# A change to a kernel

A Trainium2 kernel in raw Bass. Each change is traced through the code before it is run; then its result is given, and at the end why.

## The inputs

From the reference program:

~~~python
D_MODEL = 1024
BATCH = 1
SEQ = 1024
DEPTH = 1
DEC_BATCH = 8
DEC_SEQ = 8
PAST_LEN = 512
PAGE_SIZE = 128
DA_HEADS = 4
DA_HD = 64
DA_VD = 2 * DA_HD
DA_WIDTH = DA_HEADS * DA_VD
DA_QK = DA_HEADS * 2 * DA_HD
RW_HEADS = 8
RW_HD = 64
RW_WIDTH = RW_HEADS * RW_HD
RW_W_RANK = 64
RW_A_RANK = 64
RW_G_RANK = 128
RW_PROJ = 3 * RW_WIDTH + RW_W_RANK + RW_A_RANK + RW_G_RANK
RW_GN_EPS = 64e-5
MIX_WIDTH = DA_WIDTH + RW_WIDTH
IN_PROJ = 2 * DA_QK + DA_WIDTH + RW_PROJ
PEER_HEADS = 8
PEER_NKEYS = 128
PEER_EXPERTS = PEER_NKEYS * PEER_NKEYS
PEER_KD = 128
PEER_TOPK = 16
PEER_CHUNK = 128
ROPE_THETA = 10000.0
Q_BLOCK = 128
NORM_EPS = 1e-6
NEG_INF = -1e30
kernel_name = 'hybrid_diffattn_rwkv7_peer_step'
~~~

The reference program's inputs, by name, type and shape:

~~~text
x_prompt: float32 [1, 1024, 1024]
x_sample: float32 [8, 8, 1024]
cache_k: float32 [1, 40, 128, 4, 128]
cache_v: float32 [1, 40, 128, 4, 128]
state_wkv: float32 [1, 8, 8, 64, 64]
state_shift: float32 [1, 8, 1792]
page_table: int32 [8, 4]
attn_norm: float32 [1, 1024]
w_in: float32 [1, 1024, 3328]
w_out: float32 [1, 1024, 1024]
da_lambda_q1: float32 [1, 64]
da_lambda_k1: float32 [1, 64]
da_lambda_q2: float32 [1, 64]
da_lambda_k2: float32 [1, 64]
da_subln: float32 [1, 128]
rw_mu: float32 [1, 1792]
rw_w0: float32 [1, 512]
rw_w_up: float32 [1, 64, 512]
rw_a0: float32 [1, 512]
rw_a_up: float32 [1, 64, 512]
rw_g_up: float32 [1, 128, 512]
rw_k_k: float32 [1, 512]
rw_k_a: float32 [1, 512]
rw_r_k: float32 [1, 8, 64]
rw_ln_w: float32 [1, 512]
rw_ln_b: float32 [1, 512]
ffn_norm: float32 [1, 1024]
peer_wq: float32 [1, 1024, 2048]
peer_sub_keys: float32 [1, 8, 2, 128, 128]
peer_u: float32 [1, 16384, 1024]
peer_v: float32 [1, 16384, 1024]
final_norm: float32 [1024]
~~~

## The kernel

This version passes the check below. Parts that the changes do not touch are left out, as marked.

~~~python
from contextlib import ExitStack
import numpy as np
import concourse.bass as bass
from concourse import mybir
F32 = mybir.dt.float32
U32 = mybir.dt.uint32
I32 = mybir.dt.int32
ALU = mybir.AluOpType
ACT = mybir.ActivationFunctionType
AX_X = mybir.AxisListType.X
P = 128
D = 1024
# ... lines 13 to 23 left out
HD = 64
# ... lines 25 to 36 left out
PH = 8
NK = 128
TOPK = 16
# ... lines 40 to 78 left out
LAST = NT - 1
# ... lines 80 to 82 left out
NJ = P // 8
QUART = D // 4
PER = NJ * PH
# ... lines 86 to 112 left out
ACT_LAG, SUM_LAG = 2, 3
# ... lines 114 to 135 left out
def pulls():
    plan = []
    for t, items in enumerate(DURING):
        costs = costs_of(items)
        total, spent, i = sum(costs), 0.0, 0
        length = PER if t < len(DURING) - 1 else PER + LAST_OP_BY
# ... lines 142 to 148 left out
    return plan + [0] * (LAST * PER - len(plan))
# ... lines 150 to 156 left out
def peer(nc, T):
# ... lines 158 to 170 left out
    def begin(t):
        return min(t * PER, TOTAL)
# ... lines 173 to 176 left out
    def run(slot, stage):
# ... lines 178 to 188 left out
        for n in range(TOTAL):
            t, k = n // PER, n % PER
# ... lines 191 to 221 left out
    with ExitStack() as ctx:
# ... lines 223 to 249 left out
        part = m.sb("part", [P, 2, 2, TOPK], U32)
# ... lines 251 to 282 left out
        with ExitStack() as early:
# ... lines 284 to 289 left out
            ip_turn = e.sb("turn", [P, 2, 512])
# ... lines 291 to 419 left out
        psO = m.ps("psO", [P, 4, QUART])
# ... lines 421 to 431 left out
        f = sems("fg", """hn_in y_in gy_in pick_ready hnR_done hnR_ready gl_ready dotted gelu_done Z_ready v_used out_taken
# ... lines 433 to 465 left out
        def _(sp):
# ... lines 467 to 477 left out
            def project(tiles):
# ... lines 479 to 494 left out
                for u in range(NG * len(tiles) + 1):
# ... lines 496 to 503 left out
                    if u:
# ... lines 505 to 511 left out
                        else:
                            sp.wait_ge(ip["copied"], copied_of(g_ + 1))
                            at_ = slice((n - NV) * IG, (n - NV) * IG + cn)
# ... lines 515 to 655 left out
                        sp.wait_ge(op["summed"], 2 * t + 2)
                        load_wk(0)
                        load_wk(1)
                    if k == 15:
                        sp.wait_ge(op["added"], t + 1)
                        sp.dma_start(T["h"][rows(t, R), :], op_h[0:R]).then_inc(op["h_stored"], 16)
                    if k == 17:
                        sp.wait_ge(op["hn_ready"], t + 1)
                        sp.dma_start(hn_rows[rows(t, R), :], op_hn[0:R]).then_inc(op["hn_stored"], 16)
                    if k in (21, 24):
                        sp.wait_ge(op["scores_done"], NC * t + (k - 18) // 3)
                        load_wk((k - 21) // 3 + 2)
                    if k == 25 and t < LAST:
                        sp.wait_ge(op["hn_turned"], 2 * t + 2)
                        sp.wait_ge(op["h_stored"], 16 * (t + 1))
                        sp.wait_ge(op["hn_stored"], 16 * (t + 1))
                        load_p(t + 1)
                    yield
            def topk(t):
                for _ in range(TOPK_STEPS):
                    yield
            def load_hn(t):
                R = rows_of(t)
                sp.wait_ge(op["hn_stored"], 16 * (t + 1))
                if t:
                    sp.wait_ge(f["hnR_done"], 2 * NJ * t)
                sp.dma_start(hn[0:R, :], hn_rows[rows(t, R), :]).then_inc(f["hn_in"], 16)
            def load_gy(t):
                sp.wait_ge(c["gate_turned"], t + 1)
                for x in range(4):
                    sp.dma_start(gy[32 * x:32 * x + 32, :],
                                 T["final_norm"][x * QUART:(x + 1) * QUART].partition_broadcast(32)).then_inc(f["gy_in"], 16)
            def load_y(t):
                n = 4 if t < LAST else 2
                sp.wait_ge(op["h_stored"], 16 * (t + 1))
                for x, src in enumerate(quarters(T["h"], t)):
                    sp.dma_start(y[32 * x:32 * x + 32, 0:n, :], src).then_inc(f["y_in"], 16)
            def store_y(t):
                n = 4 if t < LAST else 2
                sp.wait_ge(f["y_ready"], t + 1)
                for x, dst in enumerate(quarters(T["y_all"], t)):
                    sp.dma_start(dst, y[32 * x:32 * x + 32, 0:n, :]).then_inc(f["y_stored"], 16)
            def slot(n):
                t, k = n // PER, n % PER
                if n == 0:
                    project_stored(passes[-1])
                    for i in range(2):
                        sp.wait_ge(wk_stored[i], 16 * PH)
                    load_hn(0)
# ... lines 705 to 711 stand in the diff
                    load_y(t)
                if t < LAST and k == 118:
                    load_hn(t + 1)
            run(slot, {"ip": project, "wk": fold_keys, "tm": mix_in_time, "at": attend, "op": project_out, "topk": topk})
            store_y(LAST)
            sp.wait_ge(f["y_stored"], 64 * NT)
            sp.wait_ge(s["state_stored"], 32)
        @block.gpsimd
        def _(pool):
            nc.gpsimd.memset(eps[:, 0:1], EPS).then_inc(set_up, 1)
            nc.gpsimd.memset(eps[:, 1:2], GN_EPS).then_inc(set_up, 1)
            nc.gpsimd.memset(Z[:], 0.0).then_inc(set_up, 1)
            nc.gpsimd.memset(Sp[:], 0.0).then_inc(set_up, 1)
            nc.gpsimd.memset(state[:], 0.0).then_inc(set_up, 1)
            nc.gpsimd.memset(wa_0[:], 0.0).then_inc(set_up, 1)
            nc.gpsimd.memset(ones[:], 1.0).then_inc(set_up, 1)
            def project(tiles):
                for _ in range(steps_of(("ip", tiles))):
                    yield
            def fold_keys(_):
                for _ in range(WK_STEPS):
                    yield
            def mix_in_time(t):
                for _ in TM_LABELS:
                    yield
            def project_out(t):
                for _ in range(OP_STEPS):
                    yield
            def attend(t):
                if t < LAST:
                    for _ in range(AT_STEPS):
                        yield
                    return
                def pages_of(dst, src, sem, b):
                    for n in range(NPAGE):
                        pool.indirect_dma_start(dst[b % 2][:, n, :], None, T[src], bass.IndirectOffsetOnAxis(
                            ap=pidx[:, b * NPAGE + n:b * NPAGE + n + 1], axis=0)).then_inc(sem[b % 2], 16)
                for k in range(SB_LEAD):
                    if k == SB_LEAD - 1:
                        pool.wait_ge(at["pidx_ready"], 1)
                        pool.wait_ge(s["state_stored"], 32)
                        for b in range(2):
                            pages_of(kp, "cache_k", kp_in, b)
                            pages_of(vp, "cache_v", vp_in, b)
                    yield
                for k in range(SB_STEPS * (SB - 1) + SB_LONG):
                    for b in range(SB):
                        if k - SB_STEPS * b == 9 and b + 2 < SB:
                            pool.wait_ge(at["kp_turned"], 2 * b + 2)
# ... lines 761 to 770 left out
            def slot(n):
# ... lines 772 to 778 left out
                if n == begin(t):
                    pool.wait_ge(c["idx_ready"], t + 1)
                if n >= NBUF:
                    pool.wait_ge(f["v_used"], n - NBUF + 1)
# ... lines 783 to 786 left out
        def _(pe):
# ... lines 788 to 854 left out
            def from_state(n, pr, cp, bank, smp):
# ... lines 856 to 859 left out
                for i in range(2):
                    hp = slice(64 * i, 64 * i + 64)
# ... lines 862 to 865 left out
            def mix_in_time(t):
                if t == 0:
                    pe.wait_ge(tm_const_in, 16 * TM_CONSTS_IN)
                for t in (t,):
                    R, smp = rows_of(t), int(t == LAST)
                    G = 1 if smp else 2
                    NL = SLEVELS if smp else LEVELS
                    for k in TM_LABELS:
# ... lines 874 to 878 left out
                        if k == 10:
                            pe.wait_ge(s["act_part"], NA * t + LO_COPIED)
                            for n in range(2):
                                half = slice(64 * n, 64 * n + 64)
# ... lines 883 to 906 left out
                        if k in (22, 23):
                            n = k - 22
                            pe.wait_ge(s["copied"], 4 * t + 4)
                            for h in range(RH):
                                hp = slice(64 * (h % 2), 64 * (h % 2) + 64)
                                for cc in range(G):
                                    tok = slice(cc * CH, (cc + 1) * CH)
# ... lines 914 to 917 left out
                        if k == 25:
                            pe.wait_ge(s["ml_ready"], LEVELS * t + 1)
                            pe.wait_ge(s["masked"], 2 * t + 2)
                            square(0, R, G, eye, s["x_done"])
                        lv = (k - 27) // 4 + 1
                        if 27 <= k < 47 and lv < NL:
                            if (k - 27) % 4 == 0:
                                pe.wait_ge(s["t_ready"], LEVELS * t + lv)
                                pe.wait_ge(s["ml_ready"], LEVELS * t + lv + 1)
                                square(lv, R, G, Tn, s["x_done"])
                            if (k - 27) % 4 == 2:
                                pe.wait_ge(s["x_copied"], (LEVELS - 1) * t + lv)
                                for h in range(RH):
                                    for cc in range(G):
                                        cp, bank, col = slice(cc * CH, (cc + 1) * CH), h // 4, h % 4 * CH
# ... lines 933 to 939 left out
                        if 48 <= k < 48 + 6 * G:
                            u = 2 * t + cc
                            cp = slice(cc * CH, (cc + 1) * CH)
# ... lines 943 to 959 left out
                            if kc == 4:
# ... lines 961 to 963 left out
                                for h in range(RH):
                                    if h % 2 == 0:
                                        from_state(1, h // 2, cp, 1, smp)
                                    hc = slice(h * CH, (h + 1) * CH)
# ... lines 968 to 972 left out
                                if not smp:
                                    for h in range(RH):
                                        hp = slice(64 * (h % 2), 64 * (h % 2) + 64)
                                        hc = slice(h * CH, (h + 1) * CH)
# ... lines 977 to 980 left out
                        if smp and k in (55, 57, 59, 61):
                            part, n = (k - 55) // 4, (k - 55) // 2 % 2
                            cp = slice(0, CH)
                            pe.wait_ge(s["big_ready"], (k - 55) // 2 + 1)
                            pe.wait_ge(s["y_centered"], t + 1)
                            for h in range(4 * part, 4 * part + 4):
                                hp = slice(64 * (h % 2), 64 * (h % 2) + 64)
# ... lines 988 to 992 left out
            def square(lv, R, G, right, done):
                for h in range(RH):
                    for cc in range(G):
                        cp = slice(cc * CH, (cc + 1) * CH)
# ... lines 997 to 1000 left out
            def attend(t):
# ... lines 1002 to 1004 left out
                for t in (t,):
                    n = (t + 1) * P
                    for k in range(AT_STEPS):
# ... lines 1008 to 1016 left out
                        if 7 <= k < 39:
                            if kh == 0:
                                pe.wait_ge(at["copied"], 2 * t + 2)
                                pe.wait_ge(at["o_copied"], u)
                                for cc in range(2):
                                    part = slice(cc * HD, (cc + 1) * HD)
                                    for k0 in range(0, n, 512):
                                        kn = min(512, n - k0)
                                        last = nc.tensor.matmul(B[:, 2 * cc + k0 // 512, 0:kn], qT[part, h, :],
                                                                kT[part, h, k0:k0 + kn], start=True, stop=True)
# ... lines 1027 to 1126 left out
                        if n0 == 6:
                            last.then_inc(op["summed"], 1)
                    if k == 17:
                        pe.wait_ge(op["hn_ready"], t + 1)
                        for n in range(KD):
                            last = nc.tensor.transpose(B[:, n // 4, n % 4 * P:n % 4 * P + R], op_hn[0:R, n * P:(n + 1) * P],
                                                       ident[0:R, 0:R])
                            if n % 4 == 3:
                                last.then_inc(op["hn_turned"], 1)
                    if 19 <= k < 19 + 3 * NC and (k - 19) % 3 < 2:
                        n_, q_ = (k - 19) // 3, (k - 19) % 3
                        if q_ == 0:
                            pe.wait_ge(op["hnT"], 2 * t + 2)
                            pe.wait_ge(wk_in[n_ % 2], 16 * (2 * t + n_ // 2 + 1))
                        for n in range(4 * q_, 4 * q_ + 4):
                            last = nc.tensor.matmul(B[0:R, n_, :], mix[:].rearrange("p (k t) -> p k t", k=KD)[:, n, 0:R],
                                                    wkr[:, n_ % 2, :, n, :], start=(n == 0), stop=(n == KD - 1))
                        if q_ == 1:
                            last.then_inc(op["scores_done"], 1)
                    yield
            def topk(t):
                for k in range(TOPK_STEPS):
                    if k == TOPK_STEPS - 3:
                        pe.wait_ge(c["idxE_ready"], t + 1)
                        pe.wait_ge(f["y_root"], max(t - 1, 0))
                        for h in range(PH):
                            last = nc.tensor.matmul(psW[:, h * NJ:(h + 1) * NJ], spread[:, h].rearrange("p i k -> p (i k)"),
                                                    by8[:], start=True, stop=True)
                        last.then_inc(c["idx_turned"], 1)
                    if k == TOPK_STEPS - 2:
                        pe.wait_ge(c["idx_ready"], t + 1)
                        pe.wait_ge(c["gateE_ready"], t + 1)
                        for h in range(PH):
                            last = nc.tensor.matmul(psW[:, PER + h * NJ:PER + (h + 1) * NJ],
                                                    spread[:, h].rearrange("p i k -> p (i k)"), by8[:], start=True, stop=True)
                        last.then_inc(c["gate_turned"], 1)
                    yield
            def repeat_hn(g_, half):
                t, j, _ = slots[g_ * PH]
                if half == 0:
                    pe.wait_ge(f["hn_in"], 16 * (t + 1))
                    pe.wait_ge(f["pick_ready"], g_ + 1)
                pe.wait_ge(f["hnR_ready"], 2 * g_ + half)
                nc.tensor.matmul(psH[:], pick[:].rearrange("p i k -> p (i k)"),
                                 hn[:, half * 512:(half + 1) * 512], start=True, stop=True).then_inc(f["hnR_done"], 1)
            def sum_y(t):
                pe.wait_ge(f["y_squared"], 4 * (t + 1))
                pe.wait_ge(c["gate_ready"], min(t + 2, NT))
                nc.tensor.matmul(psW[:, 0:4], mod32[:].rearrange("p x r -> p (x r)"), st[:, 4:8],
# ... lines 1176 to 1185 stand in the diff
                                            start=(turn == 0 and h == 0), stop=False, skip_group_check=True)
                last.then_inc(f["v_used"], 1)
            def slot(n):
                t, j, h = slots[n]
                if n == 0:
                    repeat_hn(0, 0)
                    repeat_hn(0, 1)
                if h in (2, 5) and n - h + PH < TOTAL:
# ... lines 1194 to 1200 stand in the diff
                v_sum(n)
            sum_y(LAST)
        @block.scalar
        def _(act):
            act.wait_ge(set_up, 7)
            def project(tiles):
                base = units_before(tiles)
                for i, t in enumerate(tiles):
                    yield
                    act.wait_ge(ip_x_in[t % 2], 16 * (t // 2 + 1))
                    if i == 0 and base:
                        act.wait_ge(ip["rotated"], rotated_of(base))
                    nc.scalar.activation(ip_turn[:].rearrange("p a b -> p (a b)"), ip_xs[t % 2], ACT.Square, accum_out=ip_r[:, 0, t:t + 1]
                                         ).then_inc(ip["summed"], 1)
                    act.wait_ge(ip["summed"], t + 1)
                    nc.scalar.activation(ip_r[:, 1, t:t + 1], ip_r[:, 0, t:t + 1], ACT.Sqrt, bias=eps[:, 0:1],
                                         scale=1.0 / D).then_inc(ip["squared"], 1)
                    yield
                    yield
                for u in range(NG * len(tiles) + 1):
                    if u:
                        g_ = base + u - 1
                        t, n = ip_units[g_]
                        if n >= NQ:
                            act.wait_ge(ip["done"], g_ + 1)
                            act.wait_ge(ip_stored[g_ % 2], stored_of(g_, g_ % 2))
                            act.wait_ge(ip["scaled"], t + 1)
                            nc.scalar.activation(ip_o[:, g_ % 2, 0, 0:cols_of(n)], ipB[:, g_ % 3, 0:cols_of(n)], ACT.Copy,
                                                 scale=ip_r[:, 2, t:t + 1]).then_inc(ip["copied"], 1)
                    if base == 0 and u == NG:
                        act.wait_ge(at["lam_dots"], 1)
                        nc.scalar.activation(lam[:, 0:2], lam[:, 2:4], ACT.Exp).then_inc(at["lam_exp"], 1)
                    yield
                    yield
            def fold_keys(_):
                for k in range(WK_STEPS):
                    u = k - 1
                    if 0 <= u < len(wk_units) and wk_units[u][2] == 0:
                        what, c_, _ = wk_units[u]
                        act.wait_ge(wk["done"], u + 1)
                        if what == "T":
                            nc.scalar.activation(wqT[:, c_ % 2, 0:512], ipB[:, u % 3, :], ACT.Copy).then_inc(wk_out[0], 1)
                        else:
                            act.wait_ge(wk_stored[c_ % 2], 16 * (c_ // 2))
                            nc.scalar.activation(wkc[:, c_ % 2, 0:4, :], ipB[:, u % 3, :].rearrange("p (k n) -> p k n", k=4),
                                                 ACT.Copy).then_inc(wk_out[0], 1)
                    yield
            def mix_in_time(t):
                for t in (t,):
                    R, smp = rows_of(t), int(t == LAST)
                    G = 1 if smp else 2
                    NL = SLEVELS if smp else LEVELS
                    for k in TM_LABELS:
# ... lines 1254 to 1301 left out
                        if 48 <= k < 48 + 6 * G:
                            u = 2 * t + cc
                            cp = slice(cc * CH, (cc + 1) * CH)
# ... lines 1305 to 1381 left out
                        square(LAST, SROWS)
                    if k == 2:
                        root(LAST, SROWS)
                    yield
            def project_out(t):
                R = rows_of(t)
                for k in range(OP_STEPS):
                    if k == 5:
                        for half in range(2):
                            act.wait_ge(op["turned"], 2 * t + half + 1)
                            nc.scalar.activation(op_mT[:, 4 * half:4 * half + 4, 0:R],
                                                 B[:, half, :].rearrange("p (k t) -> p k t", k=4)[:, :, 0:R],
                                                 ACT.Copy).then_inc(op["copied"], 1)
                    if k == 15:
                        act.wait_ge(op["added"], t + 1)
                        nc.scalar.activation(op_hn[0:R], op_h[0:R], ACT.Square, accum_out=st[0:R, 16:17]
                                             ).then_inc(op["squared"], 1)
                        act.wait_ge(op["squared"], t + 1)
                        nc.scalar.activation(st[0:R, 17:18], st[0:R, 16:17], ACT.Sqrt, bias=eps[0:R, 0:1],
                                             scale=1.0 / D).then_inc(op["root"], 1)
                    if k == 18:
                        for half in range(2):
                            act.wait_ge(op["hn_turned"], 2 * t + half + 1)
                            nc.scalar.activation(mix[:].rearrange("p (k t) -> p k t", k=KD)[:, 4 * half:4 * half + 4, 0:R],
                                                 B[:, half, :].rearrange("p (k t) -> p k t", k=4)[:, :, 0:R],
                                                 ACT.Copy).then_inc(op["hnT"], 1)
                    if k >= 21 and k % 3 == 0 and (k - 21) // 3 < NC:
                        n_ = (k - 21) // 3
                        act.wait_ge(op["scores_done"], NC * t + n_ + 1)
                        if t:
                            act.wait_ge(c["sc_read"], PH * (t - 1) + 2 * n_ + 2)
                        nc.scalar.activation(scores[0:R, 2 * n_:2 * n_ + 2, :].rearrange("p h n -> p (h n)"), B[0:R, n_, :],
                                             ACT.Copy).then_inc(op["sc_copied"], 1)
                    yield
            def topk(t):
                for k in range(TOPK_STEPS):
                    if k == TOPK_STEPS - 5:
                        act.wait_ge(c["below_ready"], t + 1)
                        nc.scalar.activation(best[:], best[:], ACT.Exp).then_inc(c["exp_done"], 1)
                    yield
            def make_pick(g_):
                j = slots[g_ * PH][1]
                act.wait_ge(f["hnR_done"], 2 * g_)
                nc.scalar.activation(pick[:], ident[:, 8 * j:8 * j + 8].unsqueeze(2).broadcast_to([P, 8, TOPK]),
                                     ACT.Copy).then_inc(f["pick_ready"], 1)
            def repeat_hn(g_, half):
                act.wait_ge(f["hnR_done"], 2 * g_ + half + 1)
                if g_ >= 2 and half == 0:
                    act.wait_ge(f["dotted"], (g_ - 1) * PH)
# ... lines 1431 to 1437 stand in the diff
                                         ).then_inc(f["y_squared"], 1)
            def root_y(t):
                act.wait_ge(f["y_summed"], t + 1)
                nc.scalar.activation(st[:, 8:12], psW[:, 0:4], ACT.Sqrt, bias=eps[:, 0:1],
                                     scale=1.0 / D).then_inc(f["y_root"], 1)
            def gate(n):
                col, h = n % NBUF, slots[n][2]
                act.wait_ge(f["dotted"], n + 1)
                nc.scalar.activation(gelu[:, col:col + 1], dot[:, col:col + 1], ACT.Gelu_apprx_tanh).then_inc(f["gelu_done"], 1)
                if h == 0:
                    act.wait_ge(f["gl_ready"], n // PH + 1)
                act.wait_ge(f["gelu_done"], n + 1)
                if n >= NZ:
                    act.wait_ge(f["v_used"], n - NZ + 1)
                nc.scalar.activation(Z[:, n % NZ, 24:32], gl[:, n // PH % 2, h, :], ACT.Copy,
                                     scale=gelu[:, col:col + 1]).then_inc(f["Z_ready"], 1)
            def slot(n):
                t, j, h = slots[n]
                if n == 0:
                    act.wait_ge(const_in, 16 * CONSTS_IN)
                    make_pick(0)
                    repeat_hn(0, 0)
                    repeat_hn(0, 1)
                if n - h + PH < TOTAL:
                    if h == 0:
                        make_pick(n // PH + 1)
                    if h in (4, 7):
# ... lines 1465 to 1473 stand in the diff
            for n in range(TOTAL - ACT_LAG, TOTAL):
                gate(n)
            norm_y(LAST)
            root_y(LAST)
        @block.vector
        def _(dve):
            dve.wait_ge(set_up, 7)
            dve.wait_ge(first_in, 16 * FIRST_IN)
            chain = Chain(dve, dve_chain)
            def constants():
                dve.wait_ge(const_in, 16 * CONSTS_IN)
                nc.vector.reduce_sum(mod8[:], ident[:].rearrange("p (j i) -> p i j", i=8), axis=AX_X)
                nc.vector.reduce_sum(by8[:], ident[:].rearrange("p (j i) -> p j i", i=8), axis=AX_X)
                for x in range(4):
                    nc.vector.reduce_sum(mod32[:, x, :], ident[:].rearrange("p (x r) -> p r x", r=32), axis=AX_X)
                chain(nc.vector.reduce_sum(lane[:], ident[:].rearrange("p (i k) -> p i k", i=8), axis=AX_X))
                for i in range(2):
                    nc.vector.tensor_tensor_reduce(lam_pr[:, i, :], lam_in[:, 2 * i, :], lam_in[:, 2 * i + 1, :], 1.0,
                                                   0.0, ALU.mult, ALU.add, lam[:, 2 + i:3 + i])
                nc.vector.memset(hst[:], 0.0).then_inc(at["lam_dots"], 1)
                dve.wait_ge(at["lam_exp"], 1)
                chain(nc.vector.tensor_tensor(lam[:, 2:3], lam[:, 1:2], lam[:, 0:1], ALU.subtract))
                chain(nc.vector.tensor_scalar(lam[:, 3:4], lam[:, 2:3], LAM0, None, ALU.subtract))
            def project(tiles):
                base = units_before(tiles)
                for i, t in enumerate(tiles):
                    yield
                    yield
                    for half in range(2):
                        dve.wait_ge(ip["turned"], 2 * t + half + 1)
                        if i == 0 and base:
                            dve.wait_ge(ip["done"], base)
                        if i == 0 and base >= wk_base:
                            for n in range(2):
                                dve.wait_ge(wk_stored[n], 16 * PH)
                        nc.vector.tensor_tensor(ip_xT[:, i, 4 * half:4 * half + 4, :],
                                                ipB[:, half, :].rearrange("p (k t) -> p k t", k=4),
                                                ip_g[:, 4 * half:4 * half + 4].unsqueeze(2).broadcast_to([P, 4, P]),
                                                ALU.mult).then_inc(ip["xT"], 1)
                    dve.wait_ge(ip["squared"], t + 1)
                    dve.wait_ge(ip["rope_in"], 16 * (t + 1))
                    chain(nc.vector.reciprocal(ip_r[:, 2, t:t + 1], ip_r[:, 1, t:t + 1]))
                    nc.vector.tensor_scalar(ip_rope[:, i].rearrange("p a d -> p (a d)"), ip_rope[:, i].rearrange("p a d -> p (a d)"),
                                            ip_r[:, 2, t:t + 1], None, ALU.mult).then_inc(ip["scaled"], 1)
                    yield
                for u in range(NG * len(tiles) + 1):
                    if u:
                        g_ = base + u - 1
                        t, n = ip_units[g_]
                        if n < NQ:
# ... lines 1524 to 1537 left out
                            nc.vector.tensor_tensor(ip_o[:, g_ % 2, 0, :], ip_turn[:, 0, :], ip_turn[:, 1, :], ALU.add
# ... lines 1539 to 1571 left out
            def mix_in_time(t):
                if t == 0:
                    dve.wait_ge(tm_const_in, 16 * TM_CONSTS_IN)
                for t in (t,):
                    R, smp = rows_of(t), int(t == LAST)
                    G = 1 if smp else 2
# ... lines 1578 to 1584 left out
                    for k in TM_LABELS:
                        if k == 3:
# ... lines 1587 to 1591 left out
                            nc.vector.tensor_tensor(ps[0:R], ps[0:R], p[0:R], ALU.add).then_inc(s["dve_part"], 1)
# ... lines 1593 to 1605 left out
                        if k == 14:
# ... lines 1607 to 1609 left out
                            chain(nc.vector.scalar_tensor_tensor(k2[0:R], k2[0:R], 1.0, ps[0:R, W:2 * W], ALU.add, ALU.mult))
# ... lines 1611 to 1658 left out
                        if not smp:
                            if k == 47:
                                scale_state(t, 0)
                            if k in (53, 59):
# ... lines 1663 to 1665 left out
                                for i in range(2):
                                    half = slice(64 * i, 64 * i + 64)
                                    last = nc.vector.tensor_tensor(state[half], Sp[half, :, i, :], B[half, 0, 0:NPAIR * RD].rearrange(
                                        "p (n i) -> p n i", n=NPAIR), ALU.add)
# ... lines 1670 to 1675 left out
                        else:
# ... lines 1677 to 1705 left out
                            if k == 62:
                                dve.wait_ge(s["st_done"], 2 * t + 4)
                                for pr in range(NPAIR):
                                    last = nc.vector.tensor_tensor(sstate[:, pr], sstate[:, pr], B[:, pr, :].rearrange(
                                        "p (b i) -> p b i", b=SB), ALU.add)
# ... lines 1711 to 1715 left out
                        if k == (53 if smp else 60):
                            dve.wait_ge(s["yy_done"], 2 * t + G)
                            yp = heads(B[0:R, 1, :])
                            if smp:
                                yp = heads(yc[0:R])
                                chain(nc.vector.tensor_copy(yc[0:R], B[0:R, 1, :]))
                                chain(nc.vector.tensor_tensor(yp[:, 1::2, :], yp[:, 1::2, :], B[0:R, 0, 256:512].rearrange(
                                    "p (h d) -> p h d", h=NPAIR), ALU.add))
# ... lines 1724 to 1727 left out
                        if k == 61:
                            dve.wait_ge(op["scores_done"], NC * t)
                            chain(nc.vector.tensor_tensor(heads(mix[0:R, RW:2 * RW]), heads(v), over(hs[0:R, 6, :], R), ALU.mult))
                            chain(nc.vector.tensor_tensor(mix[0:R, RW:2 * RW], mix[0:R, RW:2 * RW], vec["ln_b"][0:R], ALU.add))
# ... lines 1732 to 1734 left out
                        if k == 64:
# ... lines 1736 to 1739 left out
                            chain(nc.vector.tensor_tensor(mix[0:R, RW:2 * RW], mix[0:R, RW:2 * RW], yc[0:R], ALU.add))
                            nc.vector.tensor_tensor(mix[0:R, RW:2 * RW], mix[0:R, RW:2 * RW], g[0:R], ALU.mult).then_inc(s["out_ready"], 1)
                        yield
            def scale_state(t, cc):
                for i in range(2):
                    half = slice(64 * i, 64 * i + 64)
# ... lines 1746 to 1749 left out
            def attend(t):
# ... lines 1751 to 1753 left out
                for t in (t,):
                    n = (t + 1) * P
                    for k in range(AT_STEPS):
# ... lines 1757 to 1766 left out
                        if 7 <= k < 39:
                            if kh == 1:
                                for cc in range(2):
                                    dve.wait_ge(at["scored"], 2 * u + cc + 1)
                                    sc_ = B[:, 2 * cc:2 * cc + 2, :].rearrange("p b k -> p (b k)")
                                    chain(nc.vector.tensor_tensor(sc_[:, n - P:n], sc_[:, n - P:n], causal[:], ALU.add))
# ... lines 1773 to 1775 left out
                            if kh == 3:
# ... lines 1777 to 1780 left out
                                nc.vector.scalar_tensor_tensor(prob[:, 0, 0:n], prob[:, 0, 0:n], inv[:, 0:1], prob[:, 1, 0:n],
                                                               ALU.mult, ALU.add).then_inc(at["A_ready"], 1)
# ... lines 1783 to 1799 left out
            def attend_sample():
                for k in range(SB_LEAD):
                    if k == 4:
# ... lines 1803 to 1805 left out
                        nc.vector.tensor_scalar(pidx[:], pagef[:], float(PAGE), prow[:, 0:1], ALU.mult,
                                                ALU.add).then_inc(at["pidx_ready"], 1)
                        chain(nc.vector.scalar_tensor_tensor(coefl[:], coef[:, 1:2], lam[:, 3:4], coef[:, 0:1], ALU.mult,
                                                                ALU.add))
# ... lines 1810 to 1815 left out
                for k in range(SB_STEPS * (SB - 1) + SB_LONG):
                    if k == 0:
                        dve.wait_ge(at["turned"], 2 * NT)
                        for cc in range(2):
                            for h in range(H):
                                part_ = slice(cc * HD, (cc + 1) * HD)
# ... lines 1822 to 1825 left out
                    for b in range(SB):
                        kb = k - SB_STEPS * b
                        if kb == 5:
                            dve.wait_ge(at["scored"], 2 * PT * H + b + 1)
                            chain(nc.vector.tensor_tensor(B[:, 3, 0:ST], B[:, 3, 0:ST], new_mask[:], ALU.add))
# ... lines 1831 to 1834 left out
                        if kb == 7:
                            dve.wait_ge(at["exp_done"], 2 * PT * H + b + 1)
                            chain(nc.vector.tensor_tensor(inv[:, 0:1], sums[:, 0:1], sums[:, 1:2], ALU.add))
# ... lines 1838 to 1851 left out
            def project_out(t):
                R = rows_of(t)
                for k in range(OP_STEPS):
                    if k == 14:
                        dve.wait_ge(op["summed"], 2 * t + 2)
                        dve.wait_ge(op["h_in"], 16 * (t + 1))
                        nc.vector.tensor_tensor(op_h[0:R], op_h[0:R], B[0:R, 2:4, :].rearrange("p b n -> p (b n)"),
                                                ALU.add).then_inc(op["added"], 1)
# ... lines 1860 to 1866 left out
            def topk(t):
# ... lines 1868 to 1882 left out
                def pairs(h):
                    chain(nc.vector.tensor_copy(topf[:], topi[:]))
                    chain(nc.vector.tensor_tensor(cand[:], top[:, 0].unsqueeze(3).broadcast_to([P, 2, TOPK, TOPK]),
                                                  top[:, 1].unsqueeze(2).broadcast_to([P, 2, TOPK, TOPK]), ALU.add))
# ... lines 1887 to 1893 left out
                def places(h):
                    nc.vector.tensor_scalar(part[:, 0], besti[:], 4, None, ALU.logical_shift_right)
                    chain(nc.vector.tensor_scalar(part[:, 1], besti[:], 15, None, ALU.bitwise_and))
                    chain(nc.vector.tensor_copy(partf[:], part[:]))
# ... lines 1898 to 1902 left out
                    chain(last)
                def numbers(h):
                    for cc in range(2):
                        last = nc.vector.tensor_tensor(hit[:, 2 * cc:2 * cc + 2], hit[:, 2 * cc:2 * cc + 2],
                                                       topf[:, cc].unsqueeze(2).broadcast_to([P, 2, TOPK, TOPK]), ALU.mult)
                    chain(last)
                    chain(nc.vector.reduce_sum(row[:].rearrange("p c i k -> p (c i k)"),
                                               hit[:].rearrange("p c k a -> p (c k) a"), axis=AX_X))
                    nc.vector.scalar_tensor_tensor(ef[:, h:h + 2, :], row[:, 0], float(NK), row[:, 1], ALU.mult,
                                                   ALU.add).then_inc(c["best_read"], 1)
                    dve.wait_ge(c["best_read"], PH // 2 * t + h // 2 + 1)
                for h in range(0, PH, 2):
                    for i in range(2):
                        for cc in range(2):
                            top_of(h + i, i, cc)
                            yield
                    if h == 0:
                        dve.wait_ge(c["gate_turned"], t)
                        dve.wait_ge(f["y_ready"], max(t - 1, 0))
                    pairs(h)
                    select(h, 0)
                    yield
                    select(h + 1, 1)
                    yield
                    places(h)
                    yield
                    numbers(h)
                    yield
                chain(nc.vector.tensor_copy(most[:], best[:, :, 0:1]))
                nc.vector.tensor_tensor(best[:], best[:], most[:].broadcast_to([P, PH, TOPK]),
                                        ALU.subtract).then_inc(c["below_ready"], 1)
                yield
                yield
                nc.vector.tensor_tensor(spread[:], ef[:].unsqueeze(2).broadcast_to([P, PH, 8, TOPK]),
                                        mod8[:].unsqueeze(1).unsqueeze(3).broadcast_to([P, PH, 8, TOPK]),
                                        ALU.mult).then_inc(c["idxE_ready"], 1)
                dve.wait_ge(c["exp_done"], t + 1)
                chain(nc.vector.reduce_sum(sm[:, 0, :], best[:], axis=AX_X))
                chain(nc.vector.reciprocal(sm[:, 1, :], sm[:, 0, :]))
                chain(nc.vector.tensor_tensor(best[:], best[:], sm[:, 1, :].unsqueeze(2).broadcast_to([P, PH, TOPK]), ALU.mult))
                yield
                yield
                dve.wait_ge(c["idx_turned"], t + 1)
                nc.vector.tensor_copy(idx[:, t % 2, :], psW[:, 0:PER]).then_inc(c["idx_ready"], 1)
                nc.vector.tensor_tensor(spread[:], best[:].unsqueeze(2).broadcast_to([P, PH, 8, TOPK]),
                                        mod8[:].unsqueeze(1).unsqueeze(3).broadcast_to([P, PH, 8, TOPK]),
                                        ALU.mult).then_inc(c["gateE_ready"], 1)
                yield
                dve.wait_ge(c["gate_turned"], t + 1)
# ... lines 1952 to 1962 stand in the diff
                dve.wait_ge(f["gy_in"], 64 * min(t + 1, LAST))
                chain(nc.vector.reciprocal(st[:, 12:16], st[:, 8:12]))
                for i in range(n):
                    last = nc.vector.scalar_tensor_tensor(y[:, i, :], y[:, i, :], st[:, 12 + i:13 + i], gy[:], ALU.mult,
                                                          ALU.mult)
                last.then_inc(f["y_ready"], 1)
            def spread_gate(g_):
                t, j, _ = slots[g_ * PH]
                if g_ >= 2:
                    dve.wait_ge(f["Z_ready"], (g_ - 1) * PH)
                dve.wait_ge(c["gate_ready"], t + 1)
                nc.vector.tensor_tensor(gl[:, g_ % 2], gateT[:, t % 2, :, j:j + 1].broadcast_to([P, PH, 8]),
                                        lane[:].unsqueeze(1).broadcast_to([P, PH, 8]), ALU.mult).then_inc(f["gl_ready"], 1)
            def slot(n):
                t, j, h = slots[n]
                b = n % NBUF
                if n == 0:
# ... lines 1980 to 1996 stand in the diff
    x[:SEQ] = np.asarray(inputs["x_prompt"]).reshape(SEQ, D)
    x[SEQ:SEQ + SROWS] = np.asarray(inputs["x_sample"]).reshape(SROWS, D)
    a = {"x": x}
    for name in ("cache_k", "cache_v"):
        c = np.asarray(inputs[name])
        a[name] = np.ascontiguousarray(c.reshape(-1, H * VD))
    for name in ("attn_norm", "w_in", "w_out", "da_lambda_q1", "da_lambda_k1", "da_lambda_q2", "da_lambda_k2",
                 "da_subln", "rw_mu", "rw_w0", "rw_w_up", "rw_a0", "rw_a_up", "rw_g_up", "rw_k_k", "rw_k_a",
                 "rw_ln_w", "rw_ln_b", "ffn_norm", "peer_wq"):
        a[name] = np.ascontiguousarray(np.asarray(inputs[name])[0])
    for name in ("attn_norm",):
        a[name] = np.ascontiguousarray(a[name].reshape(KD, P).T)
    a["final_norm"] = np.ascontiguousarray(inputs["final_norm"])
    a["rw_r_k"] = np.ascontiguousarray(np.asarray(inputs["rw_r_k"]).reshape(RW))
    a["sub_keys"] = np.ascontiguousarray(np.asarray(inputs["peer_sub_keys"])[0].transpose(3, 0, 1, 2))
    a["experts"] = np.concatenate([np.asarray(inputs["peer_u"])[0], np.asarray(inputs["peer_v"])[0]], axis=1)
    a["page_table"] = np.ascontiguousarray(np.asarray(inputs["page_table"]).reshape(1, SB * NPAGE).astype(np.int32))
    s = np.asarray(inputs["state_wkv"])[0]
    a["state"] = np.ascontiguousarray(s.reshape(SB, RH // 2, 2, RD, RD).transpose(2, 4, 1, 0, 3).reshape(P, RH // 2, SB, RD))
    diag = np.zeros((P, RH // 2, SB, 2, RD), np.float32)
    for i in range(2):
        diag[i * RD:(i + 1) * RD, :, :, i] = a["state"][i * RD:(i + 1) * RD]
    a["state_diag"] = diag
    a["shift"] = np.ascontiguousarray(np.asarray(inputs["state_shift"])[0])
    a["ident"] = np.eye(P, dtype=np.float32)
    a["iota16"] = np.arange(TOPK, dtype=np.float32)
    at = np.arange(P)
    a["causal"] = np.where(at[None, :] <= at[:, None], 0.0, NEG).astype(np.float32)
    step, use = at % ST, at % 32 < 16
    a["new_mask"] = np.where(np.arange(ST)[None, :] <= step[:, None], 0.0, NEG).astype(np.float32)
    a["coef"] = np.stack([at % 32 < 8, use & (at % 32 >= 8)], axis=1).astype(np.float32)
    a["pick"] = (use[:, None] & ((at // 32 * ST + step)[:, None] == np.arange(4 * ST)[None, :])).astype(np.float32)
    a["prow"] = at[:, None].astype(np.float32)
    s_, t_ = at[:, None], at[None, :]
    same = s_ // CH == t_ // CH
    a["eye"] = np.concatenate([np.eye(CH)] * 2).astype(np.float32)
    a["cum_p"] = (same * ((s_ <= t_).astype(np.float32) - (s_ % CH < CH // 2))).astype(np.float32)
    a["cum_s"] = ((s_ // ST == t_ // ST) & (s_ <= t_)).astype(np.float32)
    quarter = at // (CH // 2)
    a["tot_p"] = (quarter[:, None] == np.arange(4)[None, :]).astype(np.float32)
    a["tot_s"] = (at[:, None] // ST == np.arange(SB)[None, :]).astype(np.float32)
    sc, tc = at[:, None] % CH, np.arange(CH)[None, :]
    a["tri_p"] = np.stack([sc < tc, sc <= tc], axis=1).astype(np.float32)
    one = sc // ST == tc // ST
    a["tri_s"] = np.stack([one & (sc < tc), one & (sc <= tc)], axis=1).astype(np.float32)
    a["levels"] = np.stack([(sc >> (n + 1) == tc >> (n + 1)) & (sc >> n & 1 == 0) & (tc >> n & 1 == 1)
                            for n in range(6)], axis=1).astype(np.float32)
    a["seq_of"] = np.broadcast_to((np.arange(CH)[None, :] // ST == np.arange(SB)[:, None])[None], (P, SB, CH)).astype(np.float32)
# ... lines 2045 to 2086 left out
~~~

## The check

Each version is built for the chip and then run in the instruction-level simulator with its race detector on. The run must end, and the outputs must be finite and agree with the reference within bounds. A version can fail by a data race, a semaphore race, a deadlock, NaN or inf, wrong values, a read of memory that it has not written, or a refusal by the build. The simulator fills memory that was never written with NaN and refuses most reads of bytes that still belong to an earlier tile.

## Change 1, to the kernel above

~~~diff
--- before.py
+++ after.py
@@ -705,7 +705,7 @@
                     load_y(0)
                 if t and k == 4:
                     load_gy(t)
-                if t and k == 20:
+                if t and k == 22:
                     store_y(t - 1)
                 if t and k == 32:
                     sp.wait_ge(f["y_stored"], 64 * t)
@@ -1176,10 +1176,10 @@
                                  start=True, stop=True).then_inc(f["y_summed"], 1)
             def v_sum(n):
                 t, j, h = slots[n]
-                if n == begin(t):
-                    pe.wait_ge(f["out_taken"], t)
+                turn = j % 4
+                if t and j % 8 == 0 and h == 0:
+                    pe.wait_ge(f["out_taken"], 2 * (t - 1) + j // 8 + 1)
                 pe.wait_ge(f["Z_ready"], n + 1)
-                turn = j % 4
                 for x in range(4):
                     last = nc.tensor.matmul(psO[32 * x:32 * x + 32, j // 4, :], Z[:, n % NZ, 24 - 8 * turn:56 - 8 * turn],
                                             buf[n % NBUF][:, D + x * QUART:D + (x + 1) * QUART],
@@ -1194,7 +1194,7 @@
                     repeat_hn(n // PH + 1, (h - 2) // 3)
                 if n >= SUM_LAG:
                     v_sum(n - SUM_LAG)
-                if t and n == begin(t) + 8:
+                if t and n == begin(t) + 11:
                     sum_y(t - 1)
             run(slot, {"ip": project, "wk": fold_keys, "tm": mix_in_time, "at": attend, "op": project_out, "topk": topk})
             for n in range(TOTAL - SUM_LAG, TOTAL):
@@ -1431,7 +1431,7 @@
                 nc.scalar.activation(hnR[:, g_ % 2, half * 512:(half + 1) * 512], psH[:], ACT.Copy).then_inc(f["hnR_ready"], 1)
             def norm_y(t):
                 G = 4 if t < LAST else 2
-                act.wait_ge(f["out_taken"], t + 1)
+                act.wait_ge(f["out_taken"], 2 * t + G // 2)
                 for n in range(4):
                     act.wait_ge(f["y_squared"], 4 * t + n)
                     nc.scalar.activation(junk, y[:, min(n, G - 1), :], ACT.Square, accum_out=st[:, 4 + n:5 + n]
@@ -1465,9 +1465,9 @@
                         repeat_hn(n // PH + 1, (h - 4) // 3)
                 if n >= ACT_LAG:
                     gate(n - ACT_LAG)
-                if t and n == begin(t) + 5:
+                if t and n == begin(t) + 8:
                     norm_y(t - 1)
-                if t and n == begin(t) + 11:
+                if t and n == begin(t) + 13:
                     root_y(t - 1)
             junk = psW[:, 256:512]
             run(slot, {"ip": project, "wk": fold_keys, "tm": mix_in_time, "at": attend, "op": project_out, "topk": topk})
@@ -1952,11 +1952,12 @@
                 nc.vector.tensor_copy(gateT[:, t % 2].rearrange("p h j -> p (h j)"), psW[:, PER:2 * PER]
                                       ).then_inc(c["gate_ready"], 1)
                 yield
-            def take_out(t):
-                n = 4 if t < LAST else 2
-                dve.wait_ge(f["y_in"], 64 * (t + 1))
-                dve.wait_ge(f["v_used"], begin(t + 1))
-                nc.vector.tensor_tensor(y[:, 0:n, :], y[:, 0:n, :], psO[:, 0:n, :], ALU.add).then_inc(f["out_taken"], 1)
+            def take_out(t, i):
+                if i == 0:
+                    dve.wait_ge(f["y_in"], 64 * (t + 1))
+                dve.wait_ge(f["v_used"], begin(t) + PER // 2 * (i + 1))
+                part = slice(2 * i, 2 * i + 2)
+                nc.vector.tensor_tensor(y[:, part, :], y[:, part, :], psO[:, part, :], ALU.add).then_inc(f["out_taken"], 1)
             def norm_y(t):
                 n = 4 if t < LAST else 2
                 dve.wait_ge(f["y_root"], t + 1)
@@ -1980,17 +1981,19 @@
                     spread_gate(0)
                 if h == 0:
                     dve.wait_ge(f["hnR_ready"], 2 * (n // PH + 1))
-                if t and n == begin(t) + SUM_LAG - 1:
-                    take_out(t - 1)
+                if t and n == begin(t) + 6:
+                    take_out(t - 1, 1)
+                if t < LAST and n == begin(t) + PER // 2 + 6:
+                    take_out(t, 0)
                 dve.wait_ge(gathered[b], 16 * (n // NBUF + 1))
                 nc.vector.tensor_tensor_reduce(buf[b][:, 0:D], buf[b][:, 0:D], hnR[:, n // PH % 2, :], 1.0, 0.0, ALU.mult,
                                                ALU.add, dot[:, n % (NBUF):n % (NBUF) + 1]).then_inc(f["dotted"], 1)
                 if h == 6 and n - h + PH < TOTAL:
                     spread_gate(n // PH + 1)
-                if t and n == begin(t) + 14:
+                if t and n == begin(t) + 16:
                     norm_y(t - 1)
             run(slot, {"ip": project, "wk": fold_keys, "tm": mix_in_time, "at": attend, "op": project_out, "topk": topk})
-            take_out(LAST)
+            take_out(LAST, 0)
             norm_y(LAST)
 def host_arrays(inputs):
     x = np.zeros((ROWS, D), np.float32)
~~~

### Trace

1. The hunks in order.
- SP `slot`: `store_y(t - 1)` moves from k 20 to 22 (`y`, `y_ready`, `y_stored`).
- PE `v_sum`: the wait at `begin(t)` becomes one per half tile, `2 * (t - 1) + j // 8 + 1` on `out_taken`, at `j % 8 == 0 and h == 0` for t above 0 (`psO`).
- PE `slot`: `sum_y(t - 1)` moves from +8 to +11 (`psW`, `st`).
- ACT `norm_y`: the wait becomes `2 * t + G // 2`.
- ACT `slot`: `norm_y` moves from +5 to +8, `root_y` from +11 to +13.
- DVE `take_out(t, i)`: handles two of the four column groups of `y` and `psO`, and increments `out_taken` once per half.
- DVE `slot`: `take_out(t-1, 1)` at +6, `take_out(t, 0)` at +70, `norm_y` at +16 instead of +14; the tail calls `take_out(LAST, 0)`.

2. Sizes. `PER` is 16 × 8 = 128. There are 1024 + 64 rows, so NT = 9 and LAST = 8. The last tile has 8 values of j, so 64 slots, and TOTAL is 1024 + 64 = 1088. The definition line of TOTAL is left out, but `n = 4 if t < LAST else 2` agrees with this.

3. Count of `out_taken`. DVE issues (0,0) at slot 70, (0,1) at 134, (1,0) at 198, (1,1) at 262, and so on to (7,1) at 1030, then (8,0) after the loop. The pair (t,i) therefore brings the count to 2t+i+1.
- PE, tile 1, j = 0: needs 1, which is (0,0). Tile 1, j = 8: needs 2, which is (0,1).
- Tile 5: needs 9 = (4,0) and 10 = (4,1).
- Tile 8, j = 0: needs 15 = (7,0); it has no j = 8.
- ACT `norm_y(0)` needs 2, `norm_y(7)` needs 16, `norm_y(8)` needs 16 + 1 = 17. Each is exactly the count after the halves that it reads.

4. Count of `v_used`. One increment per n. `begin(t) + PER // 2 * (i + 1)` gives 64 for (0,0), 128 for (0,1), 704 for (5,0) and 1088 for (8,0), which is TOTAL. Each covers all the matmuls of its half, because the increment sits on the last of the four matmuls and the Trainium skill's TensorE page states that MATMULs complete in program order.

5. Does DVE now read a bank that PE is writing? `psO` is `[P, 4, QUART]`: 4 × 256 × 4 = 4096 bytes per partition. Groups 0 and 1 fill 2048 bytes, one bank; groups 2 and 3 fill the other, if `psO` starts on a bank boundary. The allocator lines are left out. The printed uses of the other PSUM tensors (`B` as four groups of 512, `psW`, `psH`) are consistent with whole-bank tensors.
At DVE slot 70 PE has left j 0..7 and writes j = 8 upward, the second bank. The next write to the first bank is tile 1's j = 0, held by `out_taken` ≥ 1. At DVE slot 134 PE is writing tile 1's j = 0 in the first bank, and the second is held until 2. The Trainium skill's PSUM page puts a collision at the same bank and quadrant, so the split along banks keeps the two engines apart.

6. Accumulation bits. `start=(turn == 0 and h == 0)` fires at j = 0, 4, 8, 12. The start at j = 4 clears the bits of the whole bank, but group 0 has finished by j = 3 and its data stay. At j = 8 the clear hits only the other bank. A partial sum still open is never cleared.

7. The `y` buffer. `load_y(0)` is issued at n = 0. `load_y(t)` is issued at k = 32 after `y_stored` ≥ 64t. `take_out(t, 0)` at +70 waits `y_in` ≥ 64(t+1), so the earlier DVE start cannot meet old data. Can (t,1) do without that wait? It runs later on the same queue, the one that already waited, and `load_y` fills all groups before the count. The two halves of `y` are disjoint.
DVE's `norm_y` reads what `take_out` wrote, but only after `y_root`, which follows ACT's wait on `out_taken`; the same-engine read-after-write is thus covered by a semaphore chain. `store_y` waits `y_ready`, and `load_y` waits the full `y_stored`.

8. Deadlock, by slot number in tile t.
- DVE +6 waits v_sum(begin−1), which PE issues at +2; its Z comes from ACT at +1, its dot from DVE at −1.
- ACT +8 waits DVE +6, and gate(begin+6) there needs DVE's dot of slot +6, issued just after `take_out`.
- PE +11 waits ACT +8. Its v_sum(begin+8) needs the gate at ACT +10, which waits for nothing from `sum_y`.
- ACT +13 waits PE +11; its repeat_hn at +12 needs PE +10.
- DVE +16 waits ACT +13 and `gy_in` from SP +4.
- SP +22 waits DVE +16; SP +32 waits the store.
- DVE +70 waits PE +66 and SP +32.
- PE +67 (tile t, j = 8) waits DVE +6.
Each edge points to an earlier slot, so no cycle among slots.

9. Background stages. DVE's `topk` waits `f["y_ready"], max(t - 1, 0)`, a count produced by DVE itself. For topk(t+1) in window t the count is t, now given at +16. Could the first `pairs` step come before slot 16? The lines that schedule topk within a window are left out. The margin shrank by two slots.

10. `psW`. ACT writes `junk`, `psW[:, 256:512]`, at +8. DVE's copy of `psW` in topk(t) precedes: `spread_gate` for tile t waits `gate_ready` ≥ t+1 before +6, and ACT waits on `out_taken` from +6. PE's topk(t+1) waits `y_root` ≥ t, so it follows `root_y(t-1)`. `sum_y(t-1)` waits `y_squared` ≥ 4t and `gate_ready` ≥ min(t+1, NT). One engine at a time in this bank.

11. `gy` is loaded at k = 4 after `gate_turned` ≥ t+1, and the tail's `min(t + 1, LAST)` asks 512, the total of eight loads. `st[:, 8:12]` is rewritten for the next tile only after a later `out_taken`, behind DVE's read of it.

12. Names and operands. `part = slice(...)` is local to `take_out`, so the SBUF `part` in `places` is untouched. The add has one PSUM input and one SBUF input, legal for VectorE. In the tail, `take_out(LAST, 0)` covers groups 0 and 1, exactly what n = 2 normalises and stores.

13. Weighing. The riskiest access is DVE's read of half of `psO` while PE writes the other half. It closes by the bank split and `pe.wait_ge(f["out_taken"], 2 * (t - 1) + j // 8 + 1)`. The residual doubts are the unseen placement of `psO` and the unseen schedule of topk. The forecast is a pass.

Verdict before the run: it passes the check (chance of passing: 90 in 100).

### Result

The version passed the check. It also gave the right result on a Trainium2 chip.

## Why change 1 passed

A near version failed with a data race:

~~~text
PsumBankConflict: PSUM bank conflict (core 0): DVE READ(pe_psO) and the earlier PE WRITE(pe_psO) both use PSUM bank 0, partitions 0-31, and nothing orders them: the earlier instruction is PE instruction #2370 and engine DVE is only synchronized with PE instructions through #2323.
Prior Instruction I-8492 :  PE Matmult wait:S[pe_fg_Z_ready]>=45 out=[dt.float32@pe_psO_set+256:[[1024, 32], [1, 256]]] in=[dt.float32@pe_buf4_set+1024:[[2048, 128], [1, 256]], dt.float32@pe_Z_set+16:[[224, 128], [1, 32]]] start_tensor_calc=False stop_tensor_calc=False tile_size=(128, 32) tile_position=(0, 0) 
[cut]
~~~

From that version to this one (the hunks that bear on the fault; 2 others are left out):

~~~diff
--- before.py
+++ after.py
@@ -1178,6 +1178,6 @@
                 t, j, h = slots[n]
                 turn = j % 4
-                if t and turn == 0 and h == 0:
-                    pe.wait_ge(f["out_taken"], 4 * (t - 1) + j // 4 + 1)
+                if t and j % 8 == 0 and h == 0:
+                    pe.wait_ge(f["out_taken"], 2 * (t - 1) + j // 8 + 1)
                 pe.wait_ge(f["Z_ready"], n + 1)
                 for x in range(4):
@@ -1956,6 +1956,7 @@
                 if i == 0:
                     dve.wait_ge(f["y_in"], 64 * (t + 1))
-                dve.wait_ge(f["v_used"], begin(t) + PER // 4 * (i + 1))
-                nc.vector.tensor_tensor(y[:, i, :], y[:, i, :], psO[:, i, :], ALU.add).then_inc(f["out_taken"], 1)
+                dve.wait_ge(f["v_used"], begin(t) + PER // 2 * (i + 1))
+                part = slice(2 * i, 2 * i + 2)
+                nc.vector.tensor_tensor(y[:, part, :], y[:, part, :], psO[:, part, :], ALU.add).then_inc(f["out_taken"], 1)
             def norm_y(t):
                 n = 4 if t < LAST else 2
@@ -1982,8 +1983,7 @@
                     dve.wait_ge(f["hnR_ready"], 2 * (n // PH + 1))
                 if t and n == begin(t) + 6:
-                    take_out(t - 1, 3)
-                for i in range(3 if t < LAST else 1):
-                    if n == begin(t) + PER // 4 * (i + 1) + 14:
-                        take_out(t, i)
+                    take_out(t - 1, 1)
+                if t < LAST and n == begin(t) + PER // 2 + 6:
+                    take_out(t, 0)
                 dve.wait_ge(gathered[b], 16 * (n // NBUF + 1))
                 nc.vector.tensor_tensor_reduce(buf[b][:, 0:D], buf[b][:, 0:D], hnR[:, n // PH % 2, :], 1.0, 0.0, ALU.mult,
~~~

The place most easily broken is DVE reading `psO` for one tile while PE still accumulates into it. `psO` is `[P, 4, QUART]` in F32, so two groups of 256 fill a 2048-byte bank.

In the near version `take_out` read a single group, `psO[:, i, :]`, at `begin(t) + PER // 4 * (i + 1) + 14`, after a wait for only `begin(t) + PER // 4 * (i + 1)` units. The message's PE matmul waits `Z_ready` ≥ 45, so n = 44, j = 5. It writes `psO_set+256`, group 1, in bank 0. The DVE side is `take_out(0, 0)`, issued at slot 46 after `v_used` ≥ 32, since every other `take_out` waits for at least 64 units, which would cover n = 44: group 0, same bank, partitions 0-31. Different columns gave no protection. The rule comes from the message and agrees with the Trainium skill's PSUM page: two engines on one bank and quadrant must be ordered.

This version takes a whole bank. `dve.wait_ge(f["v_used"], begin(t) + PER // 2 * (i + 1))` places the read after all eight values of j of that bank, and PE returns to it only past `pe.wait_ge(f["out_taken"], 2 * (t - 1) + j // 8 + 1)`. While DVE reads one bank, PE may write only the other.

The trace in hindsight. The forecast was right. Step 5 decided it, with the counts of steps 3 and 4: 1 and 2 for tile 1, 15 for tile 8, and `v_used` of 64, 128, 704 and 1088 all recount. Step 5 left open where `psO` starts. The near message settles part of it: `psO_set+256` lies in bank 0, the same bank as the DVE read of `psO`. Step 9 rested on the left-out schedule of topk; the pass shows no deadlock from it in this schedule. The definition of TOTAL in step 2 was likewise inferred, from `n = 4 if t < LAST else 2`.

To carry over. When the evacuation of a PSUM accumulator is split so that it overlaps further matmuls, compute the bytes per piece and check that each piece covers whole banks, with the writer's and the reader's semaphore counts both set per bank.
